# A change to a kernel

A Trainium2 kernel in Tile. Each change is traced through the code before it is run; then its result is given, and at the end why.

## The inputs

From the reference program:

~~~python
D_MODEL = 1024
BATCH = 1
SEQ = 512
DEPTH = 1
D_FF = 2816
HEAD_DIM = 64
NSA_HEADS = 8
NSA_KV_GROUPS = 2
NSA_HPG = NSA_HEADS // NSA_KV_GROUPS
CMP_BLOCK = 32
CMP_STRIDE = 16
CMP_HIDDEN = 256
SEL_BLOCK = 64
SEL_TOP_N = 16
SEL_Q_BLOCK = 64
WINDOW = 512
WIN_Q_BLOCK = 128
FOX_HEADS = 8
FOX_Q_BLOCK = 128
MEM_LEN = 256
MEM_HEADS = 4
MEM_HEAD_DIM = D_MODEL // MEM_HEADS
NUM_BUCKETS = 32
MAX_DISTANCE = 128
RMS_EPS = 1e-6
NEG_INF = -1e30
FORCE_BONUS = 1e4
NSA_Q = NSA_HEADS * HEAD_DIM
NSA_KV = NSA_KV_GROUPS * HEAD_DIM
FOX_W = FOX_HEADS * HEAD_DIM
IN_SPLITS = (NSA_Q, NSA_KV, NSA_KV, NSA_KV, NSA_KV, NSA_KV, NSA_KV, 3 * NSA_HEADS,
             FOX_W, FOX_W, FOX_W, FOX_HEADS, D_MODEL, D_MODEL)
IN_WIDTH = NSA_Q + 6 * NSA_KV + 3 * NSA_HEADS + 3 * FOX_W + FOX_HEADS + 2 * D_MODEL
DEPTH_2 = 2
N_HEADS = 16
N_KV_HEADS = 4
GROUP = N_HEADS // N_KV_HEADS
ATTN_WIDTH = N_HEADS * HEAD_DIM
KV_WIDTH = N_KV_HEADS * HEAD_DIM
WINDOW_2 = 128
BLOCK = 128
def setup_inputs(seed=0):
    out = dict(first_inputs(seed))
    for name, value in second_inputs(seed + 1).items():
        if name != "x":
            out[name + "_2"] = value
    return out
def setup_inputs(seed=0):
    import zlib
    import numpy as np
    out = dict(_drawn_inputs(seed))
    spreads = {}
    factors = {'ffn1_norm': 6.493,
     'mix_norm': 6.283,
     'cmp_pos_k': 5.714,
     'mem_q_norm': 8.0,
     'mem_kv_norm': 8.0,
     'ffn2_norm': 7.308,
     'norm_g_2': 2.905,
     'attn_sinks_2': 8.0}
    for name, (base, spread) in spreads.items():
        noise = np.random.default_rng([zlib.crc32(name.encode()), seed]).standard_normal(out[name].shape)
        drawn = base * np.exp(spread * noise) if base else spread * noise
        out[name] = __import__('jax').numpy.asarray(drawn.astype(out[name].dtype))
    for name, factor in factors.items():
        out[name] = (out[name] * factor).astype(out[name].dtype)
    return out
~~~

## The kernel

This version passes the check below. Parts that the changes do not touch are left out, as marked.

~~~python
import math
from contextlib import ExitStack
import numpy as np
import concourse.bass as bass
import concourse.tile as tile
from concourse import mybir
from concourse._compat import with_exitstack
F32 = mybir.dt.float32
F32R = mybir.dt.float32r
BF16 = mybir.dt.bfloat16
AF = mybir.ActivationFunctionType
OP = mybir.AluOpType
AX = mybir.AxisListType
P = 128
S = 512
DM = 1024
# ... lines 17 to 19 left out
HD = 64
ML = 256
# ... lines 22 to 31 left out
def tile_net(ctx: ExitStack, tc: tile.TileContext, A: dict, out: bass.AP):
# ... lines 33 to 40 left out
    def nm(s):
        uid[0] += 1
        return f"{s}_{uid[0]}"
# ... lines 44 to 51 left out
    def trb():
        return bank("tr")
    def pvb():
        return bank("pv")
    def tmp(dt=F32):
        return tp.tile([P, S], dt, tag="t", bufs=5, name=nm("t"))
    def small(w, tag):
        return tp.tile([P, w], F32, tag=tag, bufs=4, name=nm(tag))
    def copy(o, i, scale=1.0):
        nc.scalar.activation(o, i, AF.Copy, scale=scale)
    def low(o, i, h):
        nc.vector.tensor_sub(o, i, h.bitcast(F32))
    def split(oh, ol, t, scale=None):
        if scale is None:
            copy(oh, t)
            low(ol, t, oh)
        else:
# ... lines 69 to 74 stand in the diff
                         wp.tile([P, DM], F32R, tag="wl", name=nm("wl")))
        for z in range(cuts):
            c = slice(n * z // cuts, n * (z + 1) // cuts)
            nc.sync.dma_start(raw[:, c], src[:, c])
            split(hi[:, c], lo[:, c], raw[:, c])
        return hi, lo
    def three(o, sh, sl, mh, ml, start, stop):
        nc.tensor.matmul(o, sh, mh, start=start, stop=False)
        nc.tensor.matmul(o, sh, ml, start=False, stop=False)
        nc.tensor.matmul(o, sl, mh, start=False, stop=stop)
    def gemm_steps(o, src, kts, mh, ml, m=P, ws=None):
        base = 0
        while base < kts:
            n = min(KD, kts - base)
            hi, lo = ws or weights(src[:, base * m : (base + n) * m], n * m)
            ws = None
            for k in range(n):
                c = slice(k * m, (k + 1) * m)
                three(o, hi[:, c], lo[:, c], mh[base + k], ml[base + k],
                      base + k == 0, base + k == kts - 1)
                yield
            base += n
    def gemm(*args, **kw):
        for _ in gemm_steps(*args, **kw):
            pass
    def advance(steps, n):
        for _ in range(n):
            next(steps)
    class Backlog:
        def __init__(self):
            self.jobs = []
        def add(self, steps, n):
            self.jobs.append([steps, n])
# ... lines 108 to 110 left out
        def fill(self, n):
            while n > 0 and self.jobs:
# ... lines 113 to 117 left out
                if job[1] == 0:
                    for _ in job[0]:
# ... lines 120 to 124 left out
    class Unit:
        def __init__(self, scores, turns, products, needs=()):
            self.scores, self.turns, self.products = scores, turns, products
            self.needs = needs
    def run(units, backlog, tail=6, lag=2, look=2):
        slots = sum(len(u.scores) for u in units) + tail
        at = 0
        starts = []
        for u in units:
            starts.append((at, u))
# ... lines 135 to 137 left out
        slot = 0
        rate = 0.0
        def one_slot(score):
            nonlocal rate
            while starts and starts[0][0] <= slot + look:
                for job in starts.pop(0)[1].needs:
                    backlog.need(job)
            rate += backlog.left() / max(1, slots - slot)
# ... lines 146 to 149 left out
            if turns and turns[0][0] <= slot:
                _, t, p = turns.pop(0)
                t()
                if p:
                    products.append((slot + 1, p))
            backlog.fill(int(rate) - half)
            rate -= int(rate)
            if products and products[0][0] <= slot:
                products.pop(0)[1]()
        for u in units:
            for sc in u.scores:
                one_slot(sc)
                slot += 1
            for t, p in zip(u.turns, u.products):
                turns.append((slot + lag - 1, t, p))
        while turns or products:
            one_slot(None)
            slot += 1
    def square_in(acc, t, first, last=False, scale=1.0):
        n = t.shape[-1]
        if first:
            nc.scalar.activation(acc, t, AF.Square, scale=scale)
        else:
            q = tmp()
            nc.scalar.activation(q[:, :n], t, AF.Square, scale=scale)
# ... lines 175 to 180 left out
    def refined(lg, v, r):
        n = v.shape[-1]
        r0 = tmp()
        nc.scalar.activation(r0[:, :n], lg, AF.Exp, scale=-0.5)
# ... lines 185 to 188 left out
    def pieces(acc):
# ... lines 190 to 192 left out
        split(ah, al, acc)
# ... lines 194 to 213 left out
    def prep_tile(k, t, gain_col, acc):
        split(xh[k], xl[k], t, gain_col)
# ... lines 216 to 228 left out
    def out_project(src, yh, yl, next_tile, scale=None):
        def body(m, t):
            b = mmb()
            gemm(b, src[m], len(yh), yh, yl)
            if scale is not None:
                nc.vector.scalar_tensor_tensor(t, t, scale[0](m), scale[1], op0=OP.mult,
# ... lines 235 to 243 left out
    def token_major_steps(src, col, toks, sh, sl, dst, before=None):
        banks = [pvb() for _ in range(toks // 2)]
        for q in range(2):
            hi, lo = weights(src[q])
            for t in range(toks):
                b = banks[t // 2][:, 256 * (t % 2) : 256 * (t % 2) + 256]
                tk = slice(t * P, (t + 1) * P)
                for k4 in range(4):
                    k = 4 * q + k4
                    c = slice(k4 * 256, k4 * 256 + 256)
# ... lines 254 to 256 left out
                    mm(b, sh[k][:, tk], hi[:, c], start=first, stop=False, skip_group_check=True)
                    mm(b, sh[k][:, tk], lo[:, c], start=False, stop=False, skip_group_check=True)
                    mm(b, sl[k][:, tk], hi[:, c], start=False, stop=last, skip_group_check=True)
                    yield
# ... lines 261 to 266 left out
    def token_major(*args):
        for _ in token_major_steps(*args):
            pass
    def store_v(vt, heads):
        def dst(t, b, col):
            split(vt[:, t, heads[0] : heads[1], 0, :], vt[:, t, heads[0] : heads[1], 1, :],
                  b.rearrange("p (h d) -> p h d", d=HD), col)
        return dst
    def pair_cols(t):
        return t.rearrange("p a d -> p (a d)")
    def ffn(wgu, wd, acc, next_tile, ws=(), aside=None):
        with area("ffn") as fp:
            hh = [fp.tile([P, S], F32R, name=nm("hh")) for _ in range(NF)]
            hl = [fp.tile([P, S], F32R, name=nm("hl")) for _ in range(NF)]
            r = new_rstd()
            def up_gate(f, pg, pu):
# ... lines 283 to 287 left out
                split(hh[f], hl[f], h)
            extra = aside(fp) if aside else iter(())
            for f in range(NF):
# ... lines 291 to 299 left out
                for _ in steps:
# ... lines 301 to 304 left out
                    held = f, pg, pu
                else:
                    up_gate(f, pg, pu)
            def body(m, t):
                pd = mmb()
                gemm(pd, wd[m], NF, hh, hl)
                u = tmp()
                nc.vector.scalar_tensor_tensor(u, pd, 0.5, r, op0=OP.mult, op1=OP.mult)
                nc.vector.tensor_add(t, t, u)
            return residual(body, next_tile)
    def causal_unit(pp, qk, e, bias, diag, coef, v, first, last, open_acc, close_acc, needs=()):
        rows = slice(64 * e, 64 * e + 64)
        st = {}
        def score(i):
            def go():
                if i == 0:
# ... lines 321 to 333 stand in the diff
                nc.vector.tensor_tensor_reduce(
                    out=sc[:, :n], in0=b[:, :n], in1=bias(i), op0=OP.add, op1=OP.min,
                    scale=-1.0, scalar=3e38, accum_out=nmx[:, i : i + 1])
                w = pr[:, OFF[i] : OFF[i] + n]
                nc.scalar.activation(w, sc[:, :n], AF.Exp, scale=-1.0,
                                     bias=nmx[:, i : i + 1], accum_out=sm[:, i : i + 1])
                if i % 2:
                    g = slice(i - 1, i + 1)
                    nc.vector.reciprocal(sm[:, g], sm[:, g])
                    if coef is not None:
                        nc.vector.tensor_mul(sm[:, g], sm[:, g], coef[:, g])
                    for z in (i - 1, i):
                        w = pr[:, OFF[z] : OFF[z] + P * (z + 1)]
                        nc.gpsimd.tensor_scalar(w, w, sm[:, z : z + 1], 1.0, op0=OP.mult,
                                                op1=OP.mult)
            return go
        def turn(j):
            def go():
# ... lines 352 to 359 left out
                split(ph[:, :n], pl[:, :n], b[:, :n])
# ... lines 361 to 373 left out
        return Unit([score(i) for i in n4], [turn(j) for j in n4], [product(j) for j in n4], needs)
# ... lines 375 to 384 left out
    def fold(acc_b, o, e):
        t = tmp()
        copy(t[0:64, :], acc_b[64:128, :])
        nc.vector.tensor_add(o[64 * e : 64 * e + 64, :], acc_b[0:64, :], t[0:64, :])
    def bias_rows(fp):
# ... lines 390 to 394 left out
        yield
# ... lines 396 to 404 left out
    def forget(gf, bfc):
# ... lines 406 to 409 left out
        nc.scalar.activation(ab[0:8, :], ab[0:8, :], AF.Exp, scale=-1.0)
# ... lines 411 to 425 left out
        st = cp.tile([P, DM], F32, name=nm("st"))
# ... lines 427 to 439 left out
    def compress_steps(mp, sh, sl, which, kch, kcl, vcb, tails):
        b = mmb()
        for q in range(4):
            hi, lo = weights(A["cw1"][which, q])
            for k in range(4):
                kt = 4 * q + k
                c = slice(64 * (kt % 8), 64 * (kt % 8) + 64)
                d = slice(256 * k, 256 * k + 256)
                three(b[0:64, :256], sh[kt // 8][:, c], sl[kt // 8][:, c], hi[:, d], lo[:, d],
                      kt == 0, kt == 15)
                if kt % 2:
                    yield
        u = mp.tile([64, 256], F32, name=nm("u"))
        cub = tmp()[0:64, :256]
        copy(u, b[0:64, :256])
        nc.vector.tensor_mul(cub, u, u)
        nc.vector.tensor_scalar(cub, cub, 0.044715, 1.0, op0=OP.mult, op1=OP.add)
        nc.vector.tensor_mul(cub, cub, u)
        nc.scalar.activation(cub, cub, AF.Tanh, scale=math.sqrt(2.0 / math.pi))
        nc.vector.scalar_tensor_tensor(u, cub, 1.0, u, op0=OP.add, op1=OP.mult)
        def tail():
            bt = trb()
            for k in range(2):
                nc.tensor.transpose(bt[:, 64 * k : 64 * k + 64], u[0:64, P * k : P * (k + 1)],
                                    ident[0:64, 0:64])
            hT = tmp()
            nc.vector.tensor_scalar(hT[:, :P], bt[:, :P], 0.5, None, op0=OP.mult)
            w2 = tmp()
            b2 = trb()
            if which == 0:
                nc.sync.dma_start(w2[:, :256], A["cw2k"])
                for k in range(2):
                    nc.tensor.matmul(b2[:, :64], w2[:, P * k : P * (k + 1)],
# ... lines 473 to 479 stand in the diff
                    nc.tensor.matmul(b2[0:64, :64], hT[:, 64 * k : 64 * k + 64],
                                     w2[:, 64 * k : 64 * k + 64], start=k == 0, stop=k == 1)
                for g in range(2):
                    rw = slice(32 * g, 32 * g + 32)
                    split(vcb[rw, g, 0, :], vcb[rw, g, 1, :], b2[rw, :64])
        tails.append(tail)
    def mixer(acc, rep, next_tile, aside):
        with area("mix") as mp:
            ofh = [mp.tile([P, S], F32R, tag=f"of{k}", name=nm("ofh")) for k in range(4)]
            ofl = [mp.tile([P, S], F32R, tag=f"of{4 + k}", name=nm("ofl")) for k in range(4)]
            spare = [[[(tp if t == "xs" else mp).tile([P, S], F32R, tag=t, bufs=3 if t == "xs" else 1,
                                                      name=nm("st")) for t in z] for z in w]
# ... lines 492 to 498 stand in the diff
            vcb = mp.tile([64, 2, 2, HD], F32R, name="vcb")
            nc.vector.memset(vcb.bitcast(F32), 0.0)
            valid = mp.tile([P, NQ], F32, name="valid")
            nc.sync.dma_start(valid, A["c_valid"])
            bfc = mp.tile([8, 1], F32, name="bfc")
            nc.sync.dma_start(bfc, A["bforget"])
# ... lines 505 to 511 stand in the diff
                if scale is None:
# ... lines 513 to 519 stand in the diff
                nc.vector.tensor_mul(t, b, r)
                nc.scalar.activation(t, t, AF.Tanh, scale=0.5)
            def up_steps(t, src, oh, ol):
                b = mmb()
                yield from gemm_steps(b, src, 4, oh, ol)
                nc.vector.scalar_tensor_tensor(t, t, 1.0, b, op0=OP.add, op1=OP.mult)
            def once(go):
                go()
                yield
            def each(steps):
                for _ in steps:
                    pass
            log = Backlog()
            with area("fox") as fp:
                vf = fp.tile([P, NQ, 8, 2, HD], F32R, name="vf")
                with area("cmp") as cp:
                    bb = []
                    for which in range(2):
                        bb.append(mmb())
# ... lines 539 to 542 left out
                        each(steps)
# ... lines 544 to 549 left out
                    each(steps)
                    cdram = forget(gf, bfc)
                    sts = []
                    for which in range(2):
                        t = tmp()
                        nc.vector.tensor_mul(t, bb[which], r)
                        sts.append(blocks(cp, t, which))
                    bt = trb()
                    for i in range(NQ):
                        nc.tensor.transpose(bt[:, 32 * i : 32 * i + 32],
                                            gf[0:32, P * i : P * (i + 1)], ident[0:32, 0:32])
                    nc.scalar.activation(gates, bt[:, :P].rearrange("p (i c) -> p i c", c=32),
                                         AF.Tanh, scale=0.5)
                    nc.vector.tensor_scalar(gates, gates, 0.5, 0.5, op0=OP.mult, op1=OP.add)
                    each(token_major_steps(A["mvf"][1], rcol, NQ, xh, xl, store_v(vf, (4, 8))))
                    for st, (sh, sl) in zip(sts, spare):
                        for z in range(2):
                            t = st[:, S * z : S * z + S]
                            tc.keep_in_program_order(nc.scalar.activation(sh[z], t, AF.Copy))
                            low(sl[z], t, sh[z])
                with area("foxq") as xp, area("att") as ap:
                    units = []
# ... lines 572 to 580 stand in the diff
                                    h = 2 * p + e
# ... lines 582 to 589 stand in the diff
                            each(later(0, 0, qk))
                            each(later(0, 1, qk))
                            needs = ()
                            tails = []
                            for which in range(2):
                                log.add(compress_steps(mp, *spare[which], which, kch, kcl, vcb,
                                                       tails), KD)
                        else:
                            needs = [log.add(later(p, z, qk), KD) for z in range(2)]
                        units += fox_units(p, xp, ap, qk, vf, ofh, ofl, needs)
                        if 0 < p < 3:
                            log.add(once(lambda: tails.pop(0)()), 1)
                        if p == 3:
                            for m in range(5):
                                log.add(gate_steps(24 + m, yf[m]), KD)
                    log.fill(4)
                    run(units, log)
            with area("nsa") as np_, area("att") as ap:
# ... lines 608 to 614 stand in the diff
                    sgs.append(mp.tile([P, S], F32, tag=f"of{m}", name=nm("sg")))
                    yield from gate_steps(16 + m, sgs[m])
                side = ([(gate_steps(24 + m, yf[m]), KD) for m in range(5, KD)]
                        + [(up_steps(yf[m], A["upf"][m], ofh, ofl), 4) for m in range(KD)]
                        + [(side_steps(m), KD) for m in range(KD)])
                units = []
# ... lines 621 to 634 stand in the diff
                        while log.left() < 36 * p - 20:
                            log.add(*side.pop(0))
                        needs = (log.add(query_steps(p, st), KD),)
                    units += nsa_units(np_, ap, p, st, ks, vsw, kch, kcl, vcb, gates, valid, on[p],
                                       needs)
                for a in side[:-1]:
                    log.add(*a)
                run(units, log)
                log.add(*side[-1])
                log.fill(1000)
            with area("gate") as gp:
                onh = [gp.tile([P, S], F32R, name=nm("onh")) for _ in range(4)]
                onl = [gp.tile([P, S], F32R, name=nm("onl")) for _ in range(4)]
                yh = [gp.tile([P, S], F32R, name=nm("yh")) for _ in range(KD)]
                yl = [gp.tile([P, S], F32R, name=nm("yl")) for _ in range(KD)]
                for k in range(4):
                    split(onh[k], onl[k], on[k])
                for m in range(KD):
                    sg = sgs[m]
                    each(up_steps(sg, A["upn"][m], onh, onl))
                    nc.vector.tensor_add(sg, sg, yf[m])
                    split(yh[m], yl[m], sg, 0.5)
                def step(m, t, a):
                    next_tile(m, t, a)
                    if m:
                        next(aside)
                return out_project(A["mout"], yh, yl, step)
    def fox_units(p, xp, ap, qk, vf, ofh, ofl, needs):
        res = {}
        units = []
        for e in range(2):
            h = 2 * p + e
            def close(acc_b, e=e):
                if e == 0:
                    res["o"] = xp.tile([P, S], F32, tag="o", bufs=1, name=nm("o"))
                fold(acc_b, res["o"], e)
# ... lines 671 to 677 stand in the diff
        return units
    def nsa_bias(np_, p, rep, st):
        tb = []
        bc = np_.tile([P, NQ, 2, 32], F32, tag="bc", bufs=2, name=nm("bc"))
        nc.gpsimd.memset(bc, NEG)
        for e in range(2):
            t = np_.tile([P, S], F32, tag=f"tb{e}", bufs=2, name=nm("tb"))
            row = rep[4 * e + p, 0:1, 127 : 127 + S]
            nc.sync.dma_start(t, bass.AP(tensor=row.tensor, offset=row.offset,
                                         ap=[[639, P], [1, S]]))
            tb.append(t)
            for i in range(NQ):
                n = 8 * i + 7
                s0 = 415 - P * i
                nc.gpsimd.tensor_copy(bc[:, i, e, :n], t[:, s0 : s0 + 16 * (n - 1) + 1 : 16])
        st["tb"], st["bc"] = tb, bc
    def nsa_units(np_, ap, p, st, ks, vsw, kch, kcl, vcb, gates, valid, o, needs):
        def score(half):
# ... lines 696 to 703 stand in the diff
                pc = st["pc"] = np_.tile([P, 8, 32], F32, tag="pc", bufs=2, name=nm("pc"))
                b = trb()
                for i in range(NQ):
                    nc.tensor.transpose(b[:, 64 * i : 64 * i + 64],
                                        st["s"][0:64, P * i : P * (i + 1)], ident[0:64, 0:64])
                nc.vector.tensor_add(pc, b[:, :256].rearrange("p (a c) -> p a c", c=32),
                                     st["bc"].rearrange("p i e c -> p (i e) c"))
                cmx = small(8, "cmx")
                nc.vector.tensor_reduce(out=cmx, in_=pc, axis=AX.X, op=OP.max)
                nc.vector.tensor_sub(pc, pc, cmx.unsqueeze(2).to_broadcast([P, 8, 32]))
                nc.scalar.activation(pc, pc, AF.Exp)
                csm = small(8, "csm")
                nc.vector.tensor_reduce(out=csm, in_=pc, axis=AX.X, op=OP.add)
                nc.vector.reciprocal(csm, csm)
                c3 = csm.rearrange("p (i e) -> p i e", e=2)
                nc.vector.tensor_mul(c3, c3, valid.unsqueeze(2).to_broadcast([P, NQ, 2]))
                for z in range(2):
# ... lines 721 to 723 left out
        def turn():
            pc = st["pc"]
            bt = trb()
            for i in range(NQ):
                nc.tensor.transpose(bt[0:64, P * i : P * (i + 1)],
                                    pc[:, 2 * i : 2 * i + 2, :].rearrange("p e c -> p (e c)"),
                                    ident)
            pch = np_.tile([64, S], F32R, tag="pch", bufs=1, name=nm("pch"))
            pcl = np_.tile([64, S], F32R, tag="pcl", bufs=1, name=nm("pcl"))
            split(pch, pcl, bt[0:64, :])
            st["ph"] = pch, pcl
        units = [Unit([score(0), score(1)], [turn], [None], needs)]
        for e in range(2):
            h = 4 * e + p
            def lead(acc_b, e=e):
                vc = pair_cols(vcb[:, e])
                nc.tensor.matmul(acc_b, vc, st["ph"][0], start=True, stop=False)
                nc.tensor.matmul(acc_b, vc, st["ph"][1], start=False, stop=False)
# ... lines 742 to 748 stand in the diff
                    (lambda acc_b, e=e: fold(acc_b, o, e)) if br == 1 else None))
        return units
    def mem_tokens(late):
        kp = late.enter_context(area("memkv", "right"))
        mh = [kp.tile([P, ML], F32R, name=nm("mh")) for _ in range(KD)]
        ml = [kp.tile([P, ML], F32R, name=nm("ml")) for _ in range(KD)]
        macc = new_acc()[:, :ML]
        for k in range(KD):
            mt = tmp()[:, :ML]
            nc.sync.dma_start(mt, A["memT"][P * k : P * (k + 1), :])
            split(mh[k], ml[k], mt, gcol("memkv", k))
            square_in(macc, mt, k == 0)
            if k % 2:
                yield
        mp = pieces(macc)
        yield
        mr = kp.tile([P, ML], F32, name="mr")
        rstd(mp, mr)
        yield
        mcol = kp.tile([P, 2], F32, name="mcol")
        columns(mr, mcol, 2)
        yield
        yield mh, ml, mr, mcol
    def mem_attention(acc, mem, late, next_tile):
        mh, ml, mr, mcol = mem
        with area("mem") as mp:
            kh = [mp.tile([P, ML], F32R, name=nm("kh")) for _ in range(KD)]
            kl = [mp.tile([P, ML], F32R, name=nm("kl")) for _ in range(KD)]
            vh = [mp.tile([P, DM], F32R, name=nm("vh")) for _ in range(2)]
            vl = [mp.tile([P, DM], F32R, name=nm("vl")) for _ in range(2)]
            for m in range(KD):
# ... lines 780 to 784 left out
                split(kh[m], kl[m], t[:, :ML])
            for cb in range(4):
                def dst(t, b, col):
                    c = slice(256 * cb, 256 * cb + 256)
                    split(vh[t][:, c], vl[t][:, c], b, col)
                token_major(A["mv"][cb], mcol, 2, mh, ml, dst)
            late.close()
            with area("memq") as mq:
                oh = [mq.tile([P, S], F32R, name=nm("oh")) for _ in range(KD)]
                ol = [mq.tile([P, S], F32R, name=nm("ol")) for _ in range(KD)]
                r = new_rstd()
                log = Backlog()
                def query_steps(h, k, qk, mid=None):
                    hi, lo = (mq.tile([P, S], F32R, tag=f"q{k}{z}", bufs=2, name=nm("q"))
                              for z in range(2))
                    qk[k] = hi, lo
                    b = mmb()
                    steps = gemm_steps(b, A["mq"][2 * h + k], KD, xh, xl)
                    if mid:
                        for _ in range(4):
                            next(steps)
                            yield
                        mid()
                    yield from steps
                    t = tmp()
                    nc.vector.tensor_mul(t, b, r)
                    split(hi, lo, t)
                units = []
                for h in range(4):
                    qk = {}
                    needs = []
                    for k in range(2):
                        steps = query_steps(h, k, qk,
                                            (lambda: rstd(acc, r)) if h + k == 0 else None)
                        if h == 0:
                            for _ in steps:
                                pass
                        else:
                            needs.append(log.add(steps, KD))
                    units.append(mem_unit(mq, h, qk, kh, kl, vh, vl, oh, ol, needs))
                run(units, log, tail=0, look=1)
                return out_project(A["mo"], oh, ol, next_tile)
    def mem_unit(mp, h, qk, kh, kl, vh, vl, oh, ol, needs):
        st = {}
        def score(i2):
            def go():
# ... lines 831 to 836 left out
                for z in range(2):
                    i = 2 * i2 + z
                    c = slice(P * i, P * (i + 1))
                    d = slice(ML * z, ML * z + ML)
                    for k in range(2):
                        three(b[:, d], qk[k][0][:, c], qk[k][1][:, c], kh[2 * h + k], kl[2 * h + k],
                              k == 0, k == 1)
                g = slice(2 * i2, 2 * i2 + 2)
# ... lines 845 to 857 left out
        def turn(j):
            def go():
# ... lines 860 to 865 left out
                split(ph, pl, b)
                st[j] = ph, pl
            return go
        def product(j):
            def go():
                if j == 0:
                    return
                for k in range(2):
                    c = slice((2 * h + k) * P, (2 * h + k + 1) * P)
                    b = pvb()
                    for z in range(2):
                        three(b, vh[z][:, c], vl[z][:, c], *st[z], z == 0, z == 1)
                    split(oh[2 * h + k], ol[2 * h + k], b)
            return go
        return Unit([score(0), score(1)], [turn(0), turn(1)], [product(0), product(1)], needs)
    def attn2(acc1, accg, next_tile):
        with area("swa") as mp:
            yh = [mp.tile([P, S], F32R, name=nm("yh")) for _ in range(KD)]
            yl = [mp.tile([P, S], F32R, name=nm("yl")) for _ in range(KD)]
            band = mp.tile([P, 256], F32, name="band")
            nc.sync.dma_start(band, A["c_band"])
            nsk = mp.tile([P, 16], F32, name="nsk")
            nc.sync.dma_start(nsk, A["sinks"].broadcast_to([P, 16]))
            nc.vector.tensor_scalar(nsk, nsk, -1.0, None, op0=OP.mult)
            rcol = mp.tile([P, 4], F32, name="rcol2")
            bk = []
            r1 = new_rstd()
            r = new_rstd()
            for t2 in range(2):
                bk.append(mmb())
                steps = gemm_steps(bk[t2], A["ain"][8 + t2], KD, xh, xl)
                if t2 == 1:
                    advance(steps, 4)
                    rstd(acc1, r1)
                for _ in steps:
                    pass
            bq = total(accg)
            v = tmp()
            nc.vector.scalar_tensor_tensor(v, bq, 1.0 / DM, r1, op0=OP.mult, op1=OP.mult)
            nc.vector.tensor_mul(v, v, r1)
            nc.vector.tensor_scalar(v, v, EPS, None, op0=OP.add)
            rstd_from(v, r)
# ... lines 908 to 930 stand in the diff
                z = mp.tile([P, S], F32, tag="z", bufs=4, name=nm("z"))
                nc.vector.tensor_mul(z, b, r)
                th = tmp()
                nc.scalar.activation(th, z, AF.Tanh, scale=0.5)
                nc.vector.scalar_tensor_tensor(z, th, 1.0, z, op0=OP.add, op1=OP.mult)
                st["z"] = z
                combine(m, st)
            def combine(m, st):
                if "z" in st and "o" in st:
                    z = st["z"]
                    nc.gpsimd.tensor_mul(z, st["o"], z)
                    split(yh[m], yl[m], z, 0.5)
            units = []
            late = []
            for m in range(KD):
                t2, j4 = divmod(m, 4)
                st = {}
                steps = query_steps(m, st)
                if m == 0:
                    for _ in steps:
                        pass
                    token_major(A["av"], rcol, NQ, xh, xl, store_v(vt, (0, 4)),
                                lambda: columns(r, rcol, NQ))
                    needs = ()
                else:
                    needs = (log.add(steps, KD),)
                for e in range(2):
                    kv = 2 * t2 + e
                    hq = kv * 4 + j4
                    def close(acc_b, e=e, m=m, st=st):
                        if e == 0:
                            st["t"] = mp.tile([P, S], F32, tag="o", bufs=4, name=nm("o"))
                        fold(acc_b, st["t"], e)
# ... lines 964 to 970 stand in the diff
                if m > 1:
                    log.add(gated_steps(*late.pop(0)), KD)
            for a in late:
                log.add(gated_steps(*a), KD)
            run(units, log, tail=4, look=1)
# ... lines 976 to 982 stand in the diff
            def go():
                if i2 == 0:
                    st["p"] = mp.tile([P, NQ, 256], F32, tag="pr", bufs=2, name=nm("pr"))
# ... lines 986 to 992 stand in the diff
                    lo = 0 if i else P
# ... lines 994 to 1001 stand in the diff
                    d = slice(256 * z + lo, 256 * z + 256)
                    sc = mp.tile([P, 256], F32, tag="S2", bufs=3, name=nm("S2"))
                    nc.vector.tensor_tensor_reduce(
                        out=sc[:, lo:], in0=b[:, d], in1=band[:, lo:], op0=OP.add, op1=OP.min,
                        scale=-1.0, scalar=nsk, accum_out=nmx[:, i : i + 1])
                    nc.scalar.activation(pr[:, i, lo:], sc[:, lo:], AF.Exp, scale=-1.0,
                                         bias=nmx[:, i : i + 1], accum_out=sm[:, i : i + 1])
                g = slice(2 * i2, 2 * i2 + 2)
                es = small(2, "es")
                nc.vector.tensor_scalar(es, nmx[:, g], nsk, None, op0=OP.subtract)
                nc.scalar.activation(es, es, AF.Exp)
                nc.vector.tensor_add(sm[:, g], sm[:, g], es)
                nc.vector.reciprocal(sm[:, g], sm[:, g])
                for z in range(2):
                    i = 2 * i2 + z
                    lo = 0 if i else P
                    nc.gpsimd.tensor_scalar(pr[:, i, lo:], pr[:, i, lo:], sm[:, i : i + 1], 1.0,
                                            op0=OP.mult, op1=OP.mult)
            return go
        def turn(j2):
            def go():
# ... lines 1023 to 1033 left out
                split(ph[:, :n], pl[:, :n], b[:, :n])
                st[j2] = ph, pl
            return go
        def product(j2):
            def go():
# ... lines 1039 to 1049 left out
                if j2 == 1:
                    close(acc_b)
            return go
        return Unit([score(0), score(1)], [turn(0), turn(1)], [product(0), product(1)], needs)
    def pool_layer(acc):
        with area("pool") as mp:
            yh = [mp.tile([P, S], F32R, name=nm("yh")) for _ in range(KD)]
            yl = [mp.tile([P, S], F32R, name=nm("yl")) for _ in range(KD)]
# ... lines 1058 to 1065 left out
    def windows(up, g, r, rc, acc, yh, yl, ws):
# ... lines 1067 to 1071 left out
        for k in range(2):
            bb.append(mmb())
# ... lines 1074 to 1077 left out
            for _ in steps:
                pass
        for k in range(2):
# ... lines 1081 to 1095 left out
            ph.append(up.tile([P, S], F32R, tag=f"ph{k}", bufs=2, name=nm("ph")))
            pl.append(up.tile([P, S], F32R, tag=f"pl{k}", bufs=2, name=nm("pl")))
            split(ph[k], pl[k], p)
        for k in range(2):
# ... lines 1100 to 1104 left out
            zt.append(z)
        hi, lo = weights(A["pmix"][g], 512)
        if g == 3:
            ws += [weights(A["pout"][m]) for m in range(3)]
        for m in range(2):
            b = pvb()
            for k in range(2):
                c = slice((2 * m + k) * P, (2 * m + k + 1) * P)
                three(b, hi[:, c], lo[:, c], ph[k], pl[k], k == 0, k == 1)
# ... lines 1114 to 1116 left out
            split(yh[2 * g + m], yl[2 * g + m], t)
    def final(yh, yl, ws):
        with area("out") as op:
            for m in range(3, KD):
                ws.append(weights(A["pout"][m], out=(op.tile([P, DM], F32R, name=nm("oh")),
# ... lines 1122 to 1124 left out
            def scaled(hf, r, xg, t7=None):
                tk = slice(256 * hf, 256 * hf + 256)
# ... lines 1127 to 1137 left out
            for hf in range(2):
                tk = slice(256 * hf, 256 * hf + 256)
# ... lines 1140 to 1143 left out
                if hf == 0:
                    lead = [(mmb()[:, :256], m) for m in range(2)]
                    lead = [(b, gemm_steps(b, A["pout"][m], KD, *ys, ws=ws[m])) for b, m in lead]
                    for _, steps in lead:
                        advance(steps, KD - 2)
                for m in range(KD):
# ... lines 1150 to 1160 left out
                    for _ in steps:
# ... lines 1162 to 1169 left out
                    if m % 2 == 0:
                        xg.append(op.tile([P, 2, 256], F32, tag=f"xg{m // 2}", bufs=1 + (m < 4),
                                          name=nm("xg")))
                    copy(xg[m // 2][:, m % 2, :], t, gcol("final2", m))
# ... lines 1174 to 1180 left out
            nc.scalar.activation(lg, sb, AF.Ln, scale=1.0 / DM, bias=eps)
# ... lines 1182 to 1197 left out
    copy(ones_r, ones)
# ... lines 1199 to 1201 left out
    with area("x0") as xp0:
        x0 = [xp0.tile([P, S], F32, name=f"x0{k}") for k in range(KD)]
        def token_tile(k):
            nc.sync.dma_start(x0[k], A["xT"][P * k : P * (k + 1), :])
            split(xh[k], xl[k], x0[k], gcol("ffn1", k))
        token_tile(0)
        ws.append(weights(A["f1gu"][0, 0], cuts=2))
        for k in range(1, KD):
            token_tile(k)
        ws.append(weights(A["f1gu"][0, 1], cuts=2))
# ... lines 1212 to 1231 left out
    def prep_two(m, t, a):
        if m == 0:
            accg.append(new_acc())
        split(xh[m], xl[m], t, gains[:, c0 + m : c0 + m + 1])
# ... lines 1236 to 1264 left out
    row = np.where(dist >= 0, _bucket(dist), 32)
# ... lines 1266 to 1270 left out
def _layout(a):
# ... lines 1272 to 1282 left out
    pair = np.concatenate([np.arange(h * HD, (h + 1) * HD)
                           for p in range(4) for h in (p, 4 + p)])
    cols = [w[:, 1304:1816], w[:, 1816:2328], w[:, 512:640], w[:, 640:768], w[:, 768:896],
            w[:, 1024:1152], w[:, 0:512][:, pair], w[:, 2848:3872], w[:, 3872:4896]]
# ... lines 1287 to 1294 left out
    for n in ("cmp_pos_k", "cmp_pos_v"):
        q = a[n][0].reshape(16, 2, HD).transpose(2, 1, 0)
        pos.append(np.concatenate([q, q], axis=0))
# ... lines 1298 to 1304 left out
    d["upn"] = _tiles(a["w_up_nsa"][0][pair])
# ... lines 1306 to 1326 left out
def kernel(**inputs):
    import concourse.bacc as bacc
    from concourse.bass_utils import run_bass_kernel_spmd
# ... lines 1330 to 1342 left out
~~~

## The check

Each version is built for the chip and then run in the instruction-level simulator with its race detector on. The run must end, and the outputs must be finite and agree with the reference within bounds. A version can fail by a data race, a semaphore race, a deadlock, NaN or inf, wrong values, a read of memory that it has not written, or a refusal by the build. The simulator fills memory that was never written with NaN and refuses most reads of bytes that still belong to an earlier tile. Tile gives a tile its slot at its first write; tiles of one tag take their slots in the order in which the code first writes them, while other ready work may be reordered; a deadlock over slots is found when the kernel is built.

## Change 1, to the kernel above

~~~diff
--- before.py
+++ after.py
@@ -69,6 +69,17 @@
             copy(oh, t, scale)
             nc.vector.scalar_tensor_tensor(ol, t, scale, oh.bitcast(F32),
                                            op0=OP.mult, op1=OP.subtract)
+    def stacked(pair, t):
+        for e in range(2):
+            rows, other = slice(64 * e, 64 * e + 64), slice(64 - 64 * e, 128 - 64 * e)
+            copy(pair[e][rows, :], t[rows, :])
+            low(pair[e][other, :], t[rows, :], pair[e][rows, :])
+    def doubled(pair, lo, t):
+        for e in range(2):
+            rows, other = slice(64 * e, 64 * e + 64), slice(64 - 64 * e, 128 - 64 * e)
+            copy(pair[e][rows, :], t[rows, :])
+            copy(pair[e][other, :], t[rows, :])
+            low(lo[rows, :], t[rows, :], pair[e][rows, :])
     def weights(src, n=DM, out=None, cuts=1):
         raw = wp.tile([P, DM], F32, tag="wr", name=nm("wr"))
         hi, lo = out or (wp.tile([P, DM], F32R, tag="wh", name=nm("wh")),
@@ -321,13 +332,13 @@
                     st["p"] = pp.tile([P, 1280], F32, tag="P", bufs=2, name=nm("P"))
                     st["nmx"] = small(4, "nmx")
                     st["sm"] = small(4, "sm")
-                qh, ql, kh, kl = qk()
+                q, kd, kl = qk()
                 pr, nmx, sm = st["p"], st["nmx"], st["sm"]
                 n = P * (i + 1)
                 b = scb()
                 c = slice(P * i, P * (i + 1))
-                three(b[:, :n], qh[rows, c], ql[rows, c], kh[rows, :n], kl[rows, :n],
-                      True, not diag)
+                nc.tensor.matmul(b[:, :n], q[:, c], kd[:, :n], start=True, stop=False)
+                nc.tensor.matmul(b[:, :n], q[rows, c], kl[rows, :n], start=False, stop=not diag)
                 if diag:
                     nc.tensor.matmul(b[:, P * i : n], ident_bf, cmask_bf, start=False, stop=True)
                 sc = pp.tile([P, S], F32, tag="S", bufs=2, name=nm("S"))
@@ -473,7 +484,9 @@
                                      hT[:, 64 * k : 64 * k + 64], start=k == 0, stop=k == 1)
                 for g in range(2):
                     rw = slice(64 * g, 64 * g + 64)
-                    split(kch[rw, g, :], kcl[rw, g, :], b2[rw, 32 * g : 32 * g + 32])
+                    c = slice(32 * g, 32 * g + 32)
+                    copy(kch[:, g, g, :], b2[:, c])
+                    low(kcl[rw, g, :], b2[rw, c], kch[rw, g, g, :])
             else:
                 nc.sync.dma_start(w2[:, :P], A["cw2v"])
                 for k in range(2):
@@ -492,7 +505,7 @@
                      for w in ((("on0", "on1"), ("on2", "on3")), (("yf5", "yf6"), ("yf7", "xs")))]
             yf = [mp.tile([P, S], F32, tag=f"yf{k}", name=nm("yf")) for k in range(5)]
             on = []
-            kch = mp.tile([P, 2, 32], F32R, name="kch")
+            kch = mp.tile([P, 2, 2, 32], F32R, name="kch")
             kcl = mp.tile([P, 2, 32], F32R, name="kcl")
             nc.vector.memset(kch.bitcast(F32), 0.0)
             nc.vector.memset(kcl.bitcast(F32), 0.0)
@@ -505,7 +518,7 @@
             rcol = mp.tile([P, 4], F32, name="rcol")
             gates = mp.tile([P, NQ, 32], F32, name="gates")
             r = new_rstd()
-            def project_steps(slot, scale, hi, lo):
+            def project_steps(slot, scale, form, *out):
                 b = mmb()
                 yield from gemm_steps(b, A["mfm"][slot], KD, xh, xl)
                 t = tmp()
@@ -513,7 +526,7 @@
                     nc.vector.tensor_mul(t, b, r)
                 else:
                     nc.vector.scalar_tensor_tensor(t, b, scale, r, op0=OP.mult, op1=OP.mult)
-                split(hi, lo, t)
+                form(*out, t)
             def gate_steps(slot, t):
                 b = mmb()
                 yield from gemm_steps(b, A["mfm"][slot], KD, xh, xl)
@@ -572,9 +585,9 @@
                     for p in range(4):
                         qk = {}
                         def fox_steps(p, z, qk):
-                            for a in range(2):
-                                qk[2 * z + a] = xp.tile([P, S], F32R, tag=f"qk{2 * z + a}",
-                                                        bufs=2, name=nm("qk"))
+                            names = ("d0", "d1", "kl") if z else ("q0", "q1")
+                            for a in names:
+                                qk[a] = xp.tile([P, S], F32R, tag=a, bufs=2, name=nm(a))
                             if z == 0:
                                 for e in range(2):
                                     cb = xp.tile([P, S], F32, tag=f"cb{e}", bufs=1, name=nm("cb"))
@@ -582,8 +595,10 @@
                                     nc.sync.dma_start(
                                         cb, cdram[h : h + 1, :].broadcast_to([P, S]))
                                     qk["cb", e] = cb
-                            return project_steps(4 * z + p, None if z else 0.125, qk[2 * z],
-                                                 qk[2 * z + 1])
+                            pair = [qk[a] for a in names[:2]]
+                            if z:
+                                return project_steps(4 + p, None, doubled, pair, qk["kl"])
+                            return project_steps(p, 0.125, stacked, pair)
                         def later(p, z, qk):
                             yield from fox_steps(p, z, qk)
                         if p == 0:
@@ -608,7 +623,7 @@
                 on += [mp.tile([P, S], F32, tag=f"on{k}", name=nm("on")) for k in range(4)]
                 yf += [mp.tile([P, S], F32, tag=f"yf{k}", name=nm("yf")) for k in range(5, KD)]
                 vsw = np_.tile([P, NQ, 4, 2, HD], F32R, name="vsw")
-                ks = [[np_.tile([P, S], F32R, name=nm("ks")) for _ in range(2)]
+                ks = [[np_.tile([P, S], F32R, name=nm("ks")) for _ in range(3)]
                       for _ in range(2)]
                 sgs = []
                 def side_steps(m):
@@ -621,14 +636,14 @@
                 for p in range(4):
                     st = {}
                     def query_steps(p, st):
-                        for z in ("qh", "ql"):
-                            st[z] = np_.tile([P, S], F32R, tag=z, bufs=2, name=nm(z))
+                        st["q"] = [np_.tile([P, S], F32R, tag=z, bufs=2, name=nm(z))
+                                   for z in ("q0", "q1")]
                         nsa_bias(np_, p, rep, st)
-                        yield from project_steps(12 + p, 0.125, st["qh"], st["ql"])
+                        yield from project_steps(12 + p, 0.125, stacked, st["q"])
                     if p == 0:
                         each(query_steps(0, st))
-                        each(project_steps(10, None, *ks[0]))
-                        each(project_steps(11, None, *ks[1]))
+                        for br in range(2):
+                            each(project_steps(10 + br, None, doubled, ks[br][:2], ks[br][2]))
                         each(token_major_steps(A["mvsw"], rcol, NQ, xh, xl, store_v(vsw, (0, 4))))
                         needs = ()
                     else:
@@ -671,7 +686,7 @@
                 if e == 1:
                     split(ofh[p], ofl[p], res["o"])
             units.append(causal_unit(
-                ap, lambda: [qk[z] for z in range(4)], e,
+                ap, lambda e=e: (qk[f"q{e}"], qk[f"d{e}"], qk["kl"]), e,
                 lambda i, e=e: qk["cb", e][:, : P * (i + 1)], True, None,
                 lambda j, h=h: pair_cols(vf[:, j, h]), True, True, Accumulator(), close,
                 needs if e == 0 else ()))
@@ -696,8 +711,12 @@
             def go():
                 if half == 0:
                     b = scb()
-                    three(b[0:64, :], kch.rearrange("p e c -> p (e c)"),
-                          kcl.rearrange("p e c -> p (e c)"), st["qh"], st["ql"], True, True)
+                    for e in range(2):
+                        rows = slice(64 * e, 64 * e + 64)
+                        nc.tensor.matmul(b[0:64, :], pair_cols(kch[:, e, :, :]), st["q"][e],
+                                         start=e == 0, stop=False)
+                        nc.tensor.matmul(b[0:64, :], pair_cols(kcl[rows, :, :]), st["q"][e][rows, :],
+                                         start=False, stop=e == 1)
                     st["s"] = tmp()
                     copy(st["s"][0:64, :], b[0:64, :])
                     return
@@ -742,7 +761,7 @@
             acc = Accumulator(lead)
             for br in range(2):
                 units.append(causal_unit(
-                    ap, lambda br=br: (st["qh"], st["ql"], *ks[br]), e,
+                    ap, lambda br=br, e=e: (st["q"][e], ks[br][e], ks[br][2]), e,
                     lambda i, e=e: st["tb"][e][:, 384 - P * i :], False,
                     gates[:, :, 8 + 8 * (br + 1) + h],
                     lambda j, br=br, e=e: pair_cols(vsw[:, j, 2 * br + e]), False, br == 1, acc,
@@ -908,23 +927,21 @@
             nc.vector.tensor_mul(r, r, r1)
             ks = []
             for t2 in range(2):
-                kh = mp.tile([P, S], F32R, name=nm("kh"))
-                kl = mp.tile([P, S], F32R, name=nm("kl"))
+                kt = [mp.tile([P, S], F32R, name=nm("kt")) for _ in range(3)]
                 t = tmp()
                 nc.vector.tensor_mul(t, bk[t2], r)
-                split(kh, kl, t)
-                ks.append((kh, kl))
+                doubled(kt[:2], kt[2], t)
+                ks.append(kt)
             vt = mp.tile([P, NQ, 4, 2, HD], F32R, name="vt2")
             log = Backlog()
             def query_steps(m, st):
-                qh, ql = (mp.tile([P, S], F32R, tag=f"q{z}", bufs=2, name=nm("q"))
-                          for z in range(2))
-                st["q"] = qh, ql
+                st["q"] = [mp.tile([P, S], F32R, tag=f"q{z}", bufs=2, name=nm("q"))
+                           for z in range(2)]
                 b = trb() if m == 0 else mmb()
                 yield from gemm_steps(b, A["ain"][m], KD, xh, xl)
                 t = tmp()
                 nc.vector.scalar_tensor_tensor(t, b, 0.125, r, op0=OP.mult, op1=OP.mult)
-                split(qh, ql, t)
+                stacked(st["q"], t)
             def gated_steps(m, st):
                 b = mmb()
                 yield from gemm_steps(b, A["ain"][10 + m], KD, xh, xl)
@@ -964,7 +981,7 @@
                         if e == 1:
                             st["o"] = st["t"]
                             combine(m, st)
-                    units.append(swa_unit(mp, st, *ks[t2], e, band, nsk[:, hq : hq + 1],
+                    units.append(swa_unit(mp, st, ks[t2][e], ks[t2][2], e, band, nsk[:, hq : hq + 1],
                                           lambda j, kv=kv: pair_cols(vt[:, j, kv]), close,
                                           needs if e == 0 else ()))
                 late.append((m, st))
@@ -976,7 +993,7 @@
             log.fill(1000)
             return out_project(A["aout"], yh, yl, next_tile,
                                (lambda m: gcol("final", m), r1))
-    def swa_unit(mp, qs, kh, kl, e, band, nsk, v, close, needs):
+    def swa_unit(mp, qs, kd, kl, e, band, nsk, v, close, needs):
         rows = slice(64 * e, 64 * e + 64)
         st = {}
         def score(i2):
@@ -986,7 +1003,7 @@
                     st["nmx"] = small(4, "nmx")
                     st["sm"] = small(4, "sm")
                 pr, nmx, sm = st["p"], st["nmx"], st["sm"]
-                qh, ql = qs["q"]
+                q = qs["q"][e]
                 b = scb()
                 for z in range(2):
                     i = 2 * i2 + z
@@ -994,8 +1011,8 @@
                     c = slice(P * i, P * (i + 1))
                     ks = slice(P * (i - 1) + lo, P * (i + 1))
                     d = slice(256 * z + lo, 256 * z + 256)
-                    three(b[:, d], qh[rows, c], ql[rows, c], kh[rows, ks], kl[rows, ks],
-                          True, True)
+                    nc.tensor.matmul(b[:, d], q[:, c], kd[:, ks], start=True, stop=False)
+                    nc.tensor.matmul(b[:, d], q[rows, c], kl[rows, ks], start=False, stop=True)
                 for z in range(2):
                     i = 2 * i2 + z
                     lo = 0 if i else P
~~~

### Trace

1. The hunks in order.
- New `stacked` and `doubled`: ScalarE copies and VectorE `low` on 64-partition halves, some writing the opposite half.
- `causal_unit`: `three` on `rows` becomes a K=128 matmul plus a K=64 matmul into the `scb()` bank.
- Compress tail: `kch[:, g, g, :]` is copied from `b2[:, c]` on 128 partitions; `kcl` comes from `low`.
- `kch` grows to [P,2,2,32].
- `project_steps` takes `form`, and calls `form(*out, t)`.
- `fox_steps`: tags q0, q1, d0, d1, kl (bufs=2) replace qk0..qk3; return paths follow.
- NSA: `ks` holds three tiles per branch; tags q0, q1 replace qh, ql.
- `fox_units` lambda picks per-e tiles.
- NSA compressed score: four matmuls into `b[0:64, :]`.
- NSA `causal_unit` lambda picks per-e tiles.
- `attn2`: three `kt` tiles per t2, `stacked` queries, `swa_unit` with two matmuls per block.

2. Algebra of the score. For e=0, `stacked` puts qh of head 0 in partitions 0..63 and ql of head 0 in 64..127. `doubled` puts kh of head 0 in both halves. The K=128 matmul gives qh·kh + ql·kh. The second, `q[rows, c]` against `kl[rows, :n]`, gives qh·kl. For e=1 the high part sits in 64..127, the low part in 0..63, and `rows` = 64..127 again selects qh and kl of head 1. These are the three terms of `three`.

3. Are all bytes written before reading? `pair[e][rows]` and `pair[e][other]` cover 128 partitions in both helpers. `lo[rows]` for e=0,1 covers `kl`. In `low`, both inputs start at `rows`, so they share a quadrant and the VectorE two-input hang condition is not met. The output starts 64 partitions away; `fold` has a ScalarE read at 64 written to 0 and a VectorE write at `64 * e` from inputs at 0. The new direction is VectorE inputs at 64 with output at 0; no rule against it appears in the Trainium skill, so step 9 carries it as a small open risk.

4. Compressed keys. `b2[:, :64]` is produced with lhsT `w2[:, P * k : P * (k + 1)]`, 128 output partitions. The old code read `b2[0:64, 0:32]` for g=0 and `b2[64:128, 32:64]` for g=1. The 64 columns are the (g, block) rows of `u`, and both halves use the one weight `cw2k`, so the old reads are right only if the two 64-column halves of `w2` hold the same projection. Then `b2[:, c]` holds group g's keys in both halves. So `kch[:, 0]` is [kh0 twice | zeros] and `kch[:, 1]` is [zeros | kh1 twice], zeros from the memset. `pair_cols(kcl[0:64])` is [kl0 | 0] and `kcl[64:128]` is [0 | kl1]. The four matmuls add to rows 0..31 for head e=0 and rows 32..63 for e=1. The layout of `cw2k` is left out.

5. Accumulation flags. Causal: start on the first matmul, stop on the second or the diagonal one. NSA: `start=e == 0` on the first only, `stop=e == 1` on the last. SWA: z=0 completes its group before z=1 starts; a start clears bits, not data, so block 0 survives. The flags are sound.

6. Slots. Tags q0, q1, d0, d1, kl keep bufs=2 and the same lifetimes as the tags they replace: written in p's `needs`, read by p's units. q0 is freed after e=0 units, earlier than before. No new cycle arises. In `area("nsa")` and `area("swa")` the names q0/q1 belong to different pools.

7. Space. Fox adds one tag × 2 bufs × 2 KiB = 4 KiB per partition. NSA adds 2 × 2 KiB = 4 KiB, SWA 4 KiB, `kch` 256 bytes. The pool totals depend on lines left out and cannot be formed.

8. Neighbours on TensorE. Old causal code: three matmuls, all on partitions `rows`, one row position, one bank. New code, causal trip i=0, e=0: `matmul(b[:, :128], q[:, 0:128], kd[:, :128])` uses rows 0..127; next `matmul(b[:, :128], q[0:64, 0:128], kl[0:64, :128])` uses rows 0..63. For e=1 the second uses rows 64..127. Trip i=3 is the same with n=512. Are these two row tiles writing one bank at once? The Trainium skill, "PSUM — Partial Sum Buffer", says that different row tiles may not access one bank at the same time, and that the measured collision is between row tiles of one tiling mode. A 128-row matmul occupies every row group, so it overlaps the 64-row one in the array and is not a disjoint tile running beside it. The passing code has this pairing printed: with `diag`, a 64-row matmul is followed by the 128-row `ident_bf` matmul into the same bank. The reverse order, full then half, shares row groups equally.
The NSA score order is full(e=0), rows 0..63, full(e=1), rows 64..127. The two disjoint half tiles both write `b[0:64, :]`. They are separated by a full-array matmul, which needs all row groups. The Trainium skill, "TensorE: Matmul & The Clock Gate", states that matmuls start and end in program order. The rows 0..63 matmul shares row groups with the full one behind it, and the rows 64..127 matmul follows that one. The disjoint tiles are not adjacent, so the forbidden overlap is not established by these lines. In SWA the order is full, half, full, half with the same half each time, and no disjoint pair meets in a bank.

9. Operand legality and weighing. The operands of the changed matmuls remain F32R written by ScalarE copy or VectorE subtract, as in `split`, and `kch` and `kcl` also by the memset. lhsT and rhs start on the same partition in every call: 0 or 64. `pair_cols(kch[:, e, :, :])` merges contiguous [2,32] into 64 columns. `low(kcl[rw, g, :], b2[rw, c], kch[rw, g, g, :])` has one PSUM input and one SBUF input. `copy(kch[:, g, g, :], b2[:, c])` and that `low` read one bank from two engines, but `low` depends on the copy's output. `project_steps(4 + p, None, doubled, pair, qk["kl"])` unpacks to `doubled(pair, lo, t)`, and `stacked, pair` to `stacked(pair, t)`; the arities match.
No fault is certain on the printed lines. Possible ones, ranked: an SBUF overflow from 4 KiB of growth per area at build; a bank conflict reported between the two half-row matmuls of the NSA score; wrong values if `cw2k` were not duplicated. The riskiest new access is `matmul(b[0:64, :], pair_cols(kcl[rows, :, :]), st["q"][e][rows, :])`, closed by the full-row `matmul(b[0:64, :], pair_cols(kch[:, e, :, :]), st["q"][e])` that stands between the two halves. The version is expected to pass.

Verdict before the run: it passes the check (chance of passing: 62 in 100).

### Result

The version failed with a data race.

~~~text
PsumBankConflict: PSUM bank conflict (core 0): PE WRITE(sc_841_4612) and the earlier PE WRITE(sc_841_4612) both use PSUM bank 4, partitions 0-31, and nothing orders them: the earlier instruction is PE instruction #2720 and engine PE is only synchronized with PE instructions through #2598. PSUM collision: two Tensor Engine matmuls from different row tiles (stationary operands at SBUF partitions 0 and 64, tiling mode 64x128) write the same PSUM bank quadrant (partitions 0-63 and 0-63) without ordering. The PE array runs different row tiles of one tiling mode concurrently; on trn2 this is NRT error 1004 (PSUM_COLLISION) at 4 or more fp32 columns per matmul and silently wrong sums at 1-2 columns.
Prior Instruction I-4614 :  PE Matmult out=[dt.float32@sc_841_4612_set:[[512, 64], [1, 512]]] in=[dt.float32r@q0_813_4363_set:[[512, 64], [1, 512]], dt.float32r@kcl_2563_set:[[64, 64], [1, 64]]] start_tensor_calc=False stop_tensor_calc=False tile_size=(64, 64) tile_position=(0, 0) 
Current Instruction I-4616 :  PE Matmult out=[dt.float32@sc_841_4612_set:[[512, 64], [1, 512]]] in=[dt.float32r@q1_814_4364_set+32768:[[512, 64], [1, 512]], dt.float32r@kcl_2563_set+4096:[[64, 64], [1, 64]]] start_tensor_calc=False stop_tensor_calc=True tile_size=(64, 64) tile_position=(64, 0)  update:S[PE_49]+=4
~~~

## Trying a fix

Step 8 saw this pair and wrongly cleared it. I-4614 reads `kcl` and q0 from partition 0, tile_position=(0, 0); I-4616 reads kcl_2563_set+4096 and q1_814_4364_set+32768 from partition 64, tile_position=(64, 0). Both have tile_size=(64, 64) and write all of `b[0:64, :]` in bank 4. They are the e=0 and e=1 trips of the changed `kcl[rows, :, :]` matmul in `nsa_units`. The full-row `kch` matmul between them brings no ordering that the checker counts: PE is synchronized only through #2598, before #2720. A repair must keep both row tiles out of this bank. Dropping `rows` alone would multiply ql of one head by kl of the other, so `kcl` needs the zero-masked [P, 2, 2, 32] layout that `kch` has. The causal and SWA scores keep one half per bank, so they stay.

~~~diff
--- before.py
+++ after.py
@@ -487,5 +487,5 @@
                     c = slice(32 * g, 32 * g + 32)
                     copy(kch[:, g, g, :], b2[:, c])
-                    low(kcl[rw, g, :], b2[rw, c], kch[rw, g, g, :])
+                    low(kcl[rw, g, g, :], b2[rw, c], kch[rw, g, g, :])
             else:
                 nc.sync.dma_start(w2[:, :P], A["cw2v"])
@@ -507,5 +507,5 @@
             on = []
             kch = mp.tile([P, 2, 2, 32], F32R, name="kch")
-            kcl = mp.tile([P, 2, 32], F32R, name="kcl")
+            kcl = mp.tile([P, 2, 2, 32], F32R, name="kcl")
             nc.vector.memset(kch.bitcast(F32), 0.0)
             nc.vector.memset(kcl.bitcast(F32), 0.0)
@@ -713,8 +713,7 @@
                     b = scb()
                     for e in range(2):
-                        rows = slice(64 * e, 64 * e + 64)
                         nc.tensor.matmul(b[0:64, :], pair_cols(kch[:, e, :, :]), st["q"][e],
                                          start=e == 0, stop=False)
-                        nc.tensor.matmul(b[0:64, :], pair_cols(kcl[rows, :, :]), st["q"][e][rows, :],
+                        nc.tensor.matmul(b[0:64, :], pair_cols(kcl[:, e, :, :]), st["q"][e],
                                          start=False, stop=e == 1)
                     st["s"] = tmp()
~~~

All four matmuls of the compressed score now span 128 rows, so no two row tiles meet in its bank. The existing memset zeroes all of `kcl`; only `kcl[rw, g, g, :]` is filled, so the ql half meets zeros and the wanted qh·kl term remains. `kcl` grows by 256 bytes per partition, a small risk to the build. The later NSA and SWA scores may still hide a fault, but their half tiles do not change side within a bank. Chance of passing: 86 in 100.

The patched version passed the check.

The run confirms that the compressed score passes once its `kcl` matmuls span 128 rows; the patched version was not run on a chip. The patch cures the fault and keeps the change's form; it gives up the 64-row contraction for these two matmuls and 256 bytes per partition. "A repair must keep both row tiles out of this bank" is too strict: ordering the second half-row matmul behind the completion of the first would also meet the rule. "keep one half per bank" holds per `scb()` tile: the lines of `scb` are left out, and units of both e may get the same bank in turn, where the later tile waits for the last use of the earlier one. No other printed place needs mending.

## Why change 1 failed

The rule is in the message and in the Trainium skill, "PSUM — Partial Sum Buffer": different row tiles of one tiling mode must not write one bank and quadrant at the same time, and software has to order them. Within one tile, Tile adds nothing to queue order directly between two TensorE accesses of one bank. Whether the full-row matmul in between would keep the two apart on a chip was not run. Before the change, `three` on all 128 partitions left no 64-row tile here.

The trace in hindsight. Step 8 found the pair, "The two disjoint half tiles both write `b[0:64, :]`", and then closed it: "The disjoint tiles are not adjacent, so the forbidden overlap is not established by these lines." It took the full-row matmul between them for ordering. That matmuls start and end in program order does not exclude overlap: different row tiles run concurrently while keeping that order. Step 9 repeated the error when it called the access "closed by the full-row" matmul, and it ranked an SBUF overflow first although the total could not be formed. The patched version builds with the same growth and a larger `kcl`, so there was no overflow; its values also agree with the assumed `cw2k` layout. Step 3 says that step 9 carries the VectorE write from inputs at 64 to an output at 0 as a small open risk, but step 9 does not list it; the patched version keeps that access and passes.

To carry over. When a change makes matmuls contract over fewer than 128 rows, list the stationary start partition of every matmul that writes one PSUM tile. Two different row tiles of one tiling mode into the same bank and quadrant need real ordering, separate tiles or, as in the patch, matmuls put on one row tile; the checker does not count a full-row matmul between them as ordering.
